# A change to a kernel

A Trainium2 kernel in Tile for eight cores. Each change is traced through the code before it is run; then its result is given, and at the end why.

## The inputs

From the reference program:

~~~python
D_MODEL = 1024
BATCH = 1
SEQ = 256
DEPTH = 2
N_A_LAYERS = DEPTH // 2
N_B_LAYERS = DEPTH - N_A_LAYERS
CONV_WIDTH = 31
CONV_CH = D_MODEL
N_HEADS = 16
N_KV_GROUPS = 4
HEADS_PER_GROUP = N_HEADS // N_KV_GROUPS
HEAD_DIM = 64
CMP_LEN = 32
CMP_STRIDE = 16
SLC_LEN = 64
SLC_TOP_N = 16
WINDOW = 512
PHI_HIDDEN = 2 * HEAD_DIM
Q_BLOCK = 64
N_BRANCH = 3
N_EXPERTS = 16
N_EXPERT_GROUPS = 4
EXPERTS_PER_GROUP = N_EXPERTS // N_EXPERT_GROUPS
TOP_K = 2
D_EXPERT = 512
EPS = 1e-6
NEG_BIG = -1e30
kernel_name = "conv_nsa_yoco_moe_trunk"
_drawn_inputs = setup_float32
def setup_float32(seed: int = 0) -> dict:
    key = jax.random.key(0)
    ks = jax.random.split(key, 32)
    nrm = jax.random.normal
    f32 = jnp.float32
    res = (2.0 * DEPTH) ** -0.5
    qg = N_HEADS * HEAD_DIM + N_BRANCH * N_HEADS
    return {
        "x": nrm(ks[0], (BATCH, SEQ, D_MODEL), f32),
        "a_norm": 1.0 + 0.01 * nrm(ks[1], (N_A_LAYERS, D_MODEL), f32),
        "a_w_in": nrm(ks[2], (N_A_LAYERS, D_MODEL, 2 * CONV_CH), f32) * D_MODEL ** -0.5,
        "a_dw": nrm(ks[3], (N_A_LAYERS, CONV_WIDTH, CONV_CH), f32) * CONV_WIDTH ** -0.5,
        "a_dw_bias": 0.01 * nrm(ks[4], (N_A_LAYERS, CONV_CH), f32),
        "a_conv_norm": 1.0 + 0.01 * nrm(ks[5], (N_A_LAYERS, CONV_CH), f32),
        "a_w_out": nrm(ks[6], (N_A_LAYERS, CONV_CH, D_MODEL), f32) * CONV_CH ** -0.5 * res,
        "kv_norm": 1.0 + 0.01 * nrm(ks[7], (D_MODEL,), f32),
        "w_kv": nrm(ks[8], (D_MODEL, 6 * N_KV_GROUPS * HEAD_DIM), f32) * D_MODEL ** -0.5,
        "cmp_pe": 0.1 * nrm(ks[9], (2, CMP_LEN, HEAD_DIM), f32),
        "phi_w1": nrm(ks[10], (2, CMP_LEN * HEAD_DIM, PHI_HIDDEN), f32) * (CMP_LEN * HEAD_DIM) ** -0.5,
        "phi_b1": 0.01 * nrm(ks[11], (2, PHI_HIDDEN), f32),
        "phi_w2": nrm(ks[12], (2, PHI_HIDDEN, HEAD_DIM), f32) * PHI_HIDDEN ** -0.5,
        "k_norm": 1.0 + 0.01 * nrm(ks[13], (N_BRANCH, HEAD_DIM), f32),
        "b_norm": 1.0 + 0.01 * nrm(ks[14], (N_B_LAYERS, D_MODEL), f32),
        "b_w_in": nrm(ks[15], (N_B_LAYERS, D_MODEL, qg), f32) * D_MODEL ** -0.5,
        "b_q_norm": 1.0 + 0.01 * nrm(ks[16], (N_B_LAYERS, HEAD_DIM), f32),
        "b_w_out": nrm(ks[17], (N_B_LAYERS, N_HEADS * HEAD_DIM, D_MODEL), f32) * (N_HEADS * HEAD_DIM) ** -0.5 * res,
        "ffn_norm": 1.0 + 0.01 * nrm(ks[18], (DEPTH, D_MODEL), f32),
        "router_w": nrm(ks[19], (D_MODEL, N_EXPERTS), f32) * D_MODEL ** -0.5,
        "router_bias": 0.01 * nrm(ks[20], (N_EXPERTS,), f32),
        "moe_w1": nrm(ks[21], (DEPTH, N_EXPERTS, D_MODEL, D_EXPERT), f32) * D_MODEL ** -0.5,
        "moe_w3": nrm(ks[22], (DEPTH, N_EXPERTS, D_MODEL, D_EXPERT), f32) * D_MODEL ** -0.5,
        "moe_w2": nrm(ks[23], (DEPTH, N_EXPERTS, D_EXPERT, D_MODEL), f32) * D_EXPERT ** -0.5 * res,
    }
def setup_float32(seed=0):
    import zlib
    import numpy as np
    out = dict(_drawn_inputs(seed))
    spreads = {}
    factors = {'a_norm': 3.574,
     'a_conv_norm': 8.0,
     'kv_norm': 7.67,
     'cmp_pe': 2.828,
     'phi_b1': 34.76,
     'k_norm': 7.781,
     'b_norm': 8.0,
     'b_q_norm': 8.0}
    for name, (base, spread) in spreads.items():
        noise = np.random.default_rng([zlib.crc32(name.encode()), seed]).standard_normal(out[name].shape)
        drawn = base * np.exp(spread * noise) if base else spread * noise
        out[name] = __import__('jax').numpy.asarray(drawn.astype(out[name].dtype))
    for name, factor in factors.items():
        out[name] = (out[name] * factor).astype(out[name].dtype)
    return out
def setup_inputs():
    return {k: jnp.asarray(v).astype(jnp.bfloat16) for k, v in setup_float32(0).items()}
~~~

## The kernel

This version passes the check below. Parts that the changes do not touch are left out, as marked.

~~~python
import numpy as np
import ml_dtypes
import concourse.bass as bass
from concourse import mybir
F32 = mybir.dt.float32
BF = mybir.dt.bfloat16
F16 = mybir.dt.float16
ALU = mybir.AluOpType
ACT = mybir.ActivationFunctionType
AX = mybir.AxisListType
ALL = ("core_a", "core_b", "hbm")
GRP = ("core_a", "core_b")
RG = [list(range(8))]
EPS = 1e-6
NEG = -1e30
GOFF = 256
CAP = 128
def input_shard_spec():
    return {
        "a_dw": (None, None, ALL),
        "a_dw_bias": (None, ALL),
        "a_conv_norm": (None, ALL),
        "a_w_out": (None, None, ALL),
        "ffn_norm": (None, ALL),
        "router_w": (ALL, None),
        "b_w_out": (None, None, ALL),
        "moe_w1": (None, GRP, None, "hbm"),
        "moe_w3": (None, GRP, None, "hbm"),
        "moe_w2": (None, GRP, "hbm", None),
    }
def _consts():
    p = np.arange(128)
    ident = np.eye(128)
    ustrict = (p[:, None] < p[None, :]).astype(np.float64)
    causal = np.where(p[None, :] <= p[:, None], 0.0, NEG)
    iota = np.broadcast_to(p[None, :], (128, 128))
    cm = np.zeros((128, 2, 16))
    for tt in range(2):
        t = tt * 128 + p
        c = np.arange(16)
        ok = (c[None, :] * 16 + 31 <= t[:, None]) & (c[None, :] < 15)
        cm[:, tt, :] = np.where(ok, 0.0, NEG)
    cb = np.concatenate([ustrict, causal, iota, cm.reshape(128, 32)], axis=1)
    per = np.zeros((8, 128, 12), np.float32)
    for c in range(8):
        for g in range(4):
            per[c, :, g] = p + GOFF * g
        per[c, :, 4] = (p >= 31).astype(np.float32)
        per[c, :, 5] = GOFF * (c // 2)
        per[c, :, 8 + c // 2] = 1.0
    return ident.astype(ml_dtypes.bfloat16), cb.astype(ml_dtypes.bfloat16), per
def kernel(tc, ins, outs):
    nc = tc.nc
    out = outs[0]
# ... lines 55 to 61 left out
    with ExitStack() as st:
# ... lines 63 to 66 left out
        def T(shape, dt, name, tag=None):
            return sb.tile(shape, dt, name=name, tag=tag or name)
        def bank(dt=F32):
            return ps.tile([128, 512 if dt == F32 else 1024], dt, name="pb", tag="pb")
        def tsc(eng, o, i, s1, op0=ALU.mult, s2=None, op1=None):
            if op1 is None:
                return eng.tensor_scalar(o, i, s1, None, op0)
            return eng.tensor_scalar(o, i, s1, s2, op0, op1)
        ET = mybir.EngineType
        WORK = (ET.Pool, ET.Activation, ET.PE, ET.DVE)
        V, S, P, G = nc.vector, nc.scalar, nc.tensor, nc.gpsimd
        def dep(later, *earlier):
            for e in earlier:
                tc.add_manual_dep(later.ins, e.ins.name,
                                  mybir.DependencyInfo(mybir.DependencyClass.Sync, mybir.DependencyReason.DATA),
                                  reason="order")
        idb = T([128, 128], BF, "idb")
        x_sb = T([128, 2, 1024], BF, "x_sb", "HT")
        xo_sb = T([128, 2, 128], BF, "xo_sb")
        cb = T([128, 416], BF, "cb")
        per = T([128, 12], F32, "per")
        vr1 = T([39, 128], BF, "vr1")
        vr2 = T([54, 128], BF, "vr2")
        rb = T([128, 16], BF, "rb")
        nv = T([128, 3, 64], BF, "nv")
        kn0 = T([16, 64], BF, "kn0")
        w_in = T([128, 8, 256], BF, "w_in")
        w_out = T([128, 8, 128], BF, "w_out")
        wr = T([128, 16], BF, "wr")
        wat = T([128, 8, 518], BF, "wat")
        bwo = T([128, 8, 128], BF, "bwo")
        phi2 = T([128, 2, 64], BF, "phi2")
        w1 = [T([128, 4, 8, 256], BF, f"w1_{l}") for l in range(2)]
        w3 = [T([128, 4, 8, 256], BF, f"w3_{l}") for l in range(2)]
        w2 = [T([128, 4, 2, 1024], BF, f"w2_{l}") for l in range(2)]
        x = ins["x"]
        dma, sdma = nc.sync.dma_start, nc.scalar.dma_start
        ones16 = T([128, 128], F16, "ones16")
        V.memset(ones16[:], 1.0)
        dum = psd.tile([128, 512], F32, name="dum")
        def warm(n):
            for _ in range(n):
                P.matmul(dum[:, 0:128], lhsT=ones16[:], rhs=ones16[:], start=True, stop=True)
        warm(24)
        awi = ins["a_w_in"][0].rearrange("(k p) n -> p k n", p=128)
        apid = nc.scalar.partition_id()
# ... lines 113 to 126 left out
        dma(out=vr2[20:52, :].rearrange("l (c d) -> l c d", c=2), in_=ins["cmp_pe"][:, :, :].rearrange("c l d -> l c d"))
        dma(out=cb[:], in_=cb_d[:, :])
        dma(out=per[:], in_=per_d[bass.ds(pid, 1), :, :].rearrange("o p n -> (o p) n"))
        dma(out=wr[:], in_=ins["router_w"][:, :])
        dma(out=rb[:], in_=ins["router_bias"][:].partition_broadcast(128))
        dma(out=w_out[:], in_=ins["a_w_out"][0].rearrange("(k p) n -> p k n", p=128))
        def moe_loads(l):
            m1 = ins["moe_w1"][l].rearrange("e (k p) h -> p e k h", p=128)
            m3 = ins["moe_w3"][l].rearrange("e (k p) h -> p e k h", p=128)
            m2 = ins["moe_w2"][l].rearrange("e (m p) n -> p e m n", p=128)
            todo = []
            for hp in range(2):
                for ww, mm in ((w1, m1), (w3, m3)):
                    for e in (2 * hp, 2 * hp + 1):
                        todo.append((ww[l][:, e], mm[:, e]))
            for e in range(4):
                todo.append((w2[l][:, e], m2[:, e]))
            return todo
        def issue(todo, n, *after):
            for _ in range(n):
                if not todo:
                    return
                o, i = todo.pop(0)
                d = dma(out=o, in_=i)
                dep(d, *after)
        ml0 = moe_loads(0)
        issue(ml0, 3)
        ident = idb[:]
        ustr, causal, iota = (cb[:, 128 * i:128 * i + 128] for i in range(3))
        cmask = cb[:, 384:416].rearrange("p (t c) -> p t c", t=2)
        mhalf = T([128, 1], F32, "mhalf")
        G.memset(mhalf[:], -0.5)
        ones = T([128, 128], BF, "ones")
# ... lines 160 to 163 left out
        for g in range(4):
            G.memset(offr[:, g:g + 5:4], float(GOFF * g))
        id16 = T([128, 128], F16, "id16")
        G.tensor_copy(id16[:], ident)
        id32 = T([128, 128], F32, "id32")
        G.tensor_copy(id32[:], ident)
        scr = T([1, 8], F32, "scr")
        def table(fn):
            S.activation(scr[:], one32[0:1, 0:8], fn)
        table(ACT.Silu)
        def ag(o, i, pat, kind="repeat"):
            with tc.collective(replica_groups=RG, shared_outs=[o], sems=1) as cc:
                (recv,) = cc.sems
                inc = cc.remote_dma_broadcast_einops(o, i, remote_sem=recv, **{kind: pat})
                cc.wait_inc(recv, inc, acquire=[o])
        def ags(*pairs):
            with tc.collective(replica_groups=RG, shared_outs=[o for o, _ in pairs], sems=len(pairs)) as cc:
                incs = [cc.remote_dma_broadcast_einops(o, i, remote_sem=r, repeat="R p f -> S p R f")
                        for (o, i), r in zip(pairs, cc.sems)]
                for (o, _), r, inc in zip(pairs, cc.sems, incs):
                    cc.wait_inc(r, inc, acquire=[o])
        def powh(dst, src):
            G.tensor_tensor(dst, src, mhalf[0:dst.shape[0], 0:1].to_broadcast(list(dst.shape)), ALU.pow)
        def rstd_of(dst, src, n, k=1.0, eng=V):
            tsc(eng, dst, src, k / n, ALU.mult, k * EPS, ALU.add)
            powh(dst, dst)
        def bcast_cols(cols, name, dt=F32):
            pb = bank()
            dg = T([128, 2, 128], dt, name)
            idd, on = (id32, one32) if dt == F32 else (id16, ones16)
            for tt in range(2):
                tsc(V, dg[:, tt, :], idd[:], cols[:, tt:tt + 1])
            for tt in range(2):
                P.matmul(pb[:, 128 * tt:128 * tt + 128], lhsT=on[:], rhs=dg[:, tt, :], start=True, stop=True)
            return pb
# ... lines 199 to 207 left out
        def x_transpose(tt):
            for kk in range(8):
                P.transpose(pts[kk // 4][:, 256 * (kk % 4) + 128 * tt:256 * (kk % 4) + 128 * tt + 128],
                            x_sb[:, tt, 128 * kk:128 * kk + 128], ident)
# ... lines 212 to 221 left out
        D = T([128, 31, 128], F16, "D", "D8")
        def diag_range(eng, a, b):
            eng.tensor_tensor(D[:, a:b, :], id16[:].unsqueeze(1).to_broadcast([128, b - a, 128]),
                              dwh[:, a:b].unsqueeze(2).to_broadcast([128, b - a, 128]), ALU.mult)
# ... lines 226 to 243 left out
        for tt in range(2):
# ... lines 245 to 262 left out
        R = T([128, 256], F32, "R")
# ... lines 264 to 285 left out
        for tt in range(2):
# ... lines 287 to 300 left out
        zT = T([128, 8, 256], F16, "zT", "OT")
        ph = bank()
        for q in range(4):
            m = V.tensor_tensor(zT[:, 2 * q:2 * q + 2, :], yT[:, 2 * q:2 * q + 2, :],
                                yrb[:].unsqueeze(1).to_broadcast([128, 2, 256]), ALU.mult)
            if q == 0:
                issue(ml0, 2, m)
            S.activation(zT[:, 2 * q:2 * q + 2, :], zT[:, 2 * q:2 * q + 2, :], ACT.Silu)
            for k in (2 * q, 2 * q + 1):
                P.matmul(ph[:, 0:256], lhsT=w_out[:, k, :], rhs=zT[:, k, :], start=(k == 0), stop=(k == 7))
        V.tensor_tensor(R[:], R[:], ph[:, 0:256], ALU.add)
        phi1 = T([128, 32, 128], BF, "phi1", "D8")
        kvr = ins["w_kv"][:, :].rearrange("(k p) (i g d) -> p k i g d", p=128, i=6, g=4)
        att = []
        for col, i in ((390, 0), (454, 1), (134, 2), (198, 4), (262, 3), (326, 5)):
            att.append((wat[:, :, col:col + 64], kvr[:, :, i, bass.ds(g_id, 1), :].rearrange("p k o d -> p k (o d)")))
        bwi = ins["b_w_in"][0].rearrange("(k p) n -> p k n", p=128)
        att1 = [(wat[:, :, 6:134], bwi[:, :, bass.ds(pid * 128, 128)]),
                (wat[:, :, 0:6], bwi[:, :, bass.ds(pid * 6 + 1024, 6)]),
                (nv[:, 0, :], ins["b_q_norm"][0, :].partition_broadcast(128)),
                (nv[:, 1, :], ins["k_norm"][1, :].partition_broadcast(128)),
                (nv[:, 2, :], ins["k_norm"][2, :].partition_broadcast(128)),
                (kn0[:], ins["k_norm"][0, :].partition_broadcast(16)),
                (phi2[:], ins["phi_w2"][:, :, :].rearrange("c h d -> h c d"))]
        att2 = [(phi1[64 * c:64 * c + 64, 8 * b:8 * b + 8], ins["phi_w1"][c].rearrange("(l d) h -> d l h", d=64)[:, 8 * b:8 * b + 8])
                for b in range(4) for c in range(2)]
        att3 = [(bwo[:], ins["b_w_out"][0].rearrange("(k p) n -> p k n", p=128))]
        Y = T([128, 8, 128], BF, "Y")
        G.memset(Y[:], 0.0)
        def moe(l, last, hook):
            sq = T([128, 256], BF, "sq")
            V.tensor_tensor(sq[:], R[:], R[:], ALU.mult)
            hgb = T([128, 256], BF, "hgb")
            S.mul(hgb[:], R[:], ffg2[:, l:l + 1])
            pl = bank()
            plv = pl[:, 0:34].rearrange("p (t e) -> p t e", t=2)
            for tt in range(2):
                P.matmul(plv[:, tt, 0:16], lhsT=R[:, 128 * tt:128 * tt + 128], rhs=wrg[:, l, :], start=True, stop=True)
            for tt in range(2):
                P.matmul(plv[:, tt, 16:17], lhsT=sq[:, 128 * tt:128 * tt + 128], rhs=ones[:, 0:1], start=True, stop=True)
            pt = bank(BF)
            for tt in range(2):
                P.transpose(pt[:, 128 * tt:128 * tt + 128], hgb[:, 128 * tt:128 * tt + 128], ident)
            lp = T([128, 34], F32, "lp")
            V.tensor_copy(lp[:], pl[:, 0:34])
            LG = T([128, 8, 34], F32, "LG")
            pay = T([128, 256], BF, "pay")
            S.copy(pay[:], pt[:, 0:256])
            GA = T([128, 8, 256], BF, "GA")
            ags((LG[:], lp[:]), (GA[:], pay[:]))
            warm(62 if last else 39)
            LGv = LG[:].rearrange("p r (t e) -> p t e r", t=2)
            ms = T([128, 2, 1], F32, "ms")
            i0 = V.tensor_reduce(ms[:], LGv[:, :, 16:17, :], AX.X, ALU.add)
            rs = T([128, 2], F32, "rs")
            rstd_of(rs[:], ms[:].rearrange("p a b -> p (a b)"), 1024, 4.0)
            hook("router", i0)
            L = T([128, 2, 16], F32, "L")
            V.tensor_reduce(L[:], LGv[:, :, 0:16, :], AX.X, ALU.add)
            th = T([128, 2, 16], F32, "th")
            for tt in range(2):
# ... lines 362 to 410 left out
            XG = T([128, 8, 128], BF, "XG")
# ... lines 412 to 419 left out
            ST = T([128, 2, 128], BF, "ST")
# ... lines 421 to 441 left out
            SA = T([128, 4, 256], BF, "SA")
# ... lines 443 to 477 left out
                def down(ems, which):
                    for em in ems:
                        for b, c0, c1 in which:
                            P.matmul(py[b][0:N, 0:c1 - c0], lhsT=act[:, em, 0:N], rhs=w2[l][:, em // 2, em % 2, c0:c1],
                                     start=(em == 0), stop=(em == 7))
# ... lines 483 to 536 left out
            YR = T([128, 8, 128], BF, "YR")
# ... lines 538 to 566 left out
        wa = wat[:].bitcast(F16)
        nq = T([128, 2, 64], F32, "nq")
        kn32 = T([16, 64], F32, "kn32")
        def hook0(where, inst):
            if where == "router":
                issue(ml0, 12, inst)
                issue(att, 8)
                issue(att2, 1)
            elif where == "post":
                table(ACT.Exp)
                for k in range(8):
                    i0 = tsc(V, wa[:, k, 134:518], wat[:, k, 134:518], kvg[:, k:k + 1])
                    if k == 0:
                        issue(att1, 20, i0)
        moe(0, False, hook0)
        ml1 = moe_loads(1)
        sq = T([128, 256], BF, "sqh")
        V.tensor_tensor(sq[:], R[:], R[:], ALU.mult)
        r16 = T([128, 256], F16, "r16")
        S.copy(r16[:], R[:])
        pq = bank()
        for tt in range(2):
            P.matmul(pq[:, tt:tt + 1], lhsT=sq[:, 128 * tt:128 * tt + 128], rhs=ones[:, 0:1], start=True, stop=True)
        hsr = T([128, 2], F32, "hsr")
        i1 = V.tensor_copy(hsr[:], pq[:, 0:2])
# ... lines 592 to 595 left out
        HT = T([128, 2, 8, 128], F16, "HTa", "HT")
        ags((hsg[:], hsr[:]), (HT[:, 0], r16[:, 0:128]), (HT[:, 1], r16[:, 128:256]))
        warm(22)
        for k in range(8):
            if k % 2 == 0:
                tsc(V, wa[:, k, 0:134], wat[:, k, 0:134], bng[:, k:k + 1])
            else:
                S.mul(wa[:, k, 0:134], wat[:, k, 0:134], bng[:, k:k + 1])
        hs = T([128, 2], F32, "hs")
        i0 = V.tensor_reduce(hs[:], hsg[:].rearrange("p r c -> p c r"), AX.X, ALU.add)
        hh = T([128, 2], F32, "hh")
        rstd_of(hh[:], hs[:], 1024, 4.0)
        eh = T([128, 2], F32, "eh")
        tsc(V, eh[:], hs[:], EPS / 1024, ALU.mult, EPS * EPS, ALU.add)
        pp = [bank(), bank()]
        qsq = T([128, 2, 4, 64], F32, "qsq")
        qs = T([128, 2, 4], F32, "qs")
        rr = T([128, 2, 4], F32, "rr")
        def project(tt):
            for k in range(8):
                P.matmul(pp[tt][:, 0:390], lhsT=HT[:, tt, k, :], rhs=wa[:, k, 0:390], start=(k == 0), stop=(k == 7))
        def rr_of(tt):
            S.activation(qsq[:, tt].rearrange("p s d -> p (s d)"), pp[tt][:, 6:262], ACT.Square)
            V.tensor_reduce(qs[:, tt, :], qsq[:, tt], AX.X, ALU.add)
            tsc(V, qs[:, tt, :], qs[:, tt, :], 1.0 / 64, ALU.mult, eh[:, tt:tt + 1], ALU.add)
            powh(rr[:, tt, :], qs[:, tt, :])
        for s in range(2):
            V.scalar_tensor_tensor(nq[:, s, :], nv[:, 1 + s, :], 0.125, nv[:, 0, :], ALU.mult, ALU.mult)
        V.scalar_tensor_tensor(kn32[:], kn0[:], 0.125, nv[0:16, 0, :], ALU.mult, ALU.mult)
        vsw = T([128, 2, 2, 65], F16, "vsw")
        G.memset(vsw[:], 1.0)
        vc = T([16, 65], F16, "vc")
        G.memset(vc[:], 1.0)
        mT = T([128, 256], BF, "mT")
        G.memset(mT[:], 0.0)
        kcd = T([16, 16], F16, "kcd")
        G.memset(kcd[:], 0.0)
        gat = T([128, 2, 6], F32, "gat")
        gv = gat[:].rearrange("p t (h b) -> p t h b", b=3)
        qk = T([128, 2, 5, 64], F16, "qk")
        qT = T([128, 256], F16, "qT")
        kT = T([128, 2, 256], F16, "kT")
        hid = T([128, 2, 15], F32, "hid")
        hq = T([128, 2, 15], F32, "hq")
        gel = T([128, 2, 15], F16, "gel")
        hrb = T([128, 256], F32, "hrb")
        kct = T([128, 256], F32, "kct")
        KB = T([128, 32, 15], F16, "KB")
        nm = [T([128, 4], BF, f"nm{tt}") for tt in range(2)]
        PT = {(h, tt): T([128, 256 * (tt + 1)], F16, f"PT{h}{tt}") for h in range(2) for tt in range(2)}
        def q_norm(tt):
            for s in range(2):
                S.mul(qk[:, tt, s, :], pp[tt][:, 6 + 64 * s:70 + 64 * s], rr[:, tt, s:s + 1])
        def k_norm(tt):
            for s, c in ((2, 2), (3, 3), (4, 2)):
                V.scalar_tensor_tensor(qk[:, tt, s, :], pp[tt][:, 6 + 64 * c:70 + 64 * c], rr[:, tt, c:c + 1],
                                       nq[:, c - 2, :], ALU.mult, ALU.mult)
        def v_gates(tt):
            S.mul(vsw[:, tt, :, 0:64], pp[tt][:, 262:390].rearrange("p (s d) -> p s d", s=2), hh[:, tt:tt + 1])
            S.activation(gat[:, tt, :], pp[tt][:, 0:6], ACT.Tanh, scale=hh[:, tt:tt + 1])
        def qk_transpose(tt):
            for j, s in enumerate((0, 2, 3)):
                P.transpose(pts[tt][:, 128 * j:128 * j + 128], qk[:, tt, s:s + 2, :].rearrange("p s d -> p (s d)"), id16[:])
        def q_evac(tt):
            S.copy(qT[:, 128 * tt:128 * tt + 128], pts[tt][:, 0:128])
        def k_evac(tt):
            V.tensor_copy(kT[:, :, 128 * tt:128 * tt + 128], pts[tt][:, 128:384].rearrange("p (s t) -> p s t", s=2))
        def scores(h, tt):
            n = 128 * (tt + 1)
            rows = slice(64 * h, 64 * h + 64)
            for b in range(2):
                P.matmul(psw[h, tt][:, n * b:n * b + n], lhsT=qT[rows, 128 * tt:128 * tt + 128],
                         rhs=kT[rows, (h + b) % 2, 0:n], start=True, stop=False)
                P.matmul(psw[h, tt][:, n * b + 128 * tt:n * b + n], lhsT=ident, rhs=causal, start=False, stop=True)
        def row_max(h, tt):
            n = 128 * (tt + 1)
            V.tensor_reduce(nm[tt][:, 2 * h:2 * h + 2], psw[h, tt][:, 0:2 * n].rearrange("p (b k) -> p b k", b=2),
                            AX.X, ALU.max, negate=True)
        def max_transpose(tt):
            P.transpose(pmt[0:4, 128 * tt:128 * tt + 128], nm[tt][:], ident)
            V.tensor_copy(mT[0:4, 128 * tt:128 * tt + 128], pmt[0:4, 128 * tt:128 * tt + 128])
        def scores_t(h, tt):
            rows = slice(64 * h, 64 * h + 64)
            tok = slice(128 * tt, 128 * tt + 128)
            for j in range(tt + 1):
                for b in range(2):
                    i = 2 * j + b
                    o = psT[h, tt][:, 128 * i:128 * i + 128]
                    P.matmul(o, lhsT=kT[rows, (h + b) % 2, 128 * j:128 * j + 128], rhs=qT[rows, tok], start=True, stop=False)
                    if j == tt:
                        P.matmul(o, lhsT=causal, rhs=ident, start=False, stop=False)
                    P.matmul(o, lhsT=ident[:, 2 * h + b:2 * h + b + 1].to_broadcast([128, 128]), rhs=mT[:, tok],
                             start=False, stop=True)
        def expo(h, tt):
            S.activation(PT[h, tt][:], psT[h, tt][:, 0:256 * (tt + 1)], ACT.Exp)
        def pv(tt):
            for h in range(2):
                for b in range(2):
                    for j in range(tt + 1):
                        i = 2 * j + b
                        P.matmul(pO[tt][:, 195 * h + 65 * (b + 1):195 * h + 65 * (b + 2)],
                                 lhsT=PT[h, tt][:, 128 * i:128 * i + 128], rhs=vsw[:, j, b, :],
                                 start=(j == 0), stop=(j == tt))
        def pv_cmp(tt):
            for h in range(2):
                j = 2 * tt + h
                P.matmul(pO[tt][:, 195 * h:195 * h + 65], lhsT=PTc[0:15, 128 * j:128 * j + 128], rhs=vc[0:15, :],
                         start=True, stop=True)
        wgt = T([128, 2, 2, 3], F32, "wgt")
        prod = T([128, 2, 3, 2, 64], F16, "prod")
        def weigh(tt, b0, b1):
            o = pO[tt][:, 0:390].rearrange("p (h b d) -> p h b d", h=2, b=3)
            w = wgt[:, tt, :, b0:b1]
            V.reciprocal(w, o[:, :, b0:b1, 64])
            V.tensor_tensor(w, w, gv[:, tt, :, b0:b1], ALU.mult)
            V.tensor_tensor(prod[:, tt, b0:b1].rearrange("p b h d -> p h b d"), o[:, :, b0:b1, 0:64],
                            w.unsqueeze(3).to_broadcast([128, 2, b1 - b0, 64]), ALU.mult)
        def o_sum(tt):
            for n, b in enumerate((1, 2, 0)):
                P.matmul(poT[tt][:, 0:128], lhsT=prod[:, tt, b].rearrange("p h d -> p (h d)"), rhs=id16[:],
                         start=(n == 0), stop=(n == 2))
        def phi_half(hf):
            for l in range(16 * hf, 16 * hf + 16):
                for c in range(2):
                    P.matmul(pj[c][:, 0:15], lhsT=phi1[64 * c:64 * c + 64, l, :], rhs=KB[64 * c:64 * c + 64, l, :],
                             start=(l == 0), stop=(l == 31))
        def kb_half(eng, hf):
            eng.tensor_tensor(KB[:, 16 * hf:16 * hf + 16, :],
                              kct[:, 16 * hf:16 * hf + 240].rearrange("p (i l) -> p l i", l=16),
                              peT[:, 16 * hf:16 * hf + 16].unsqueeze(2).to_broadcast([128, 16, 15]), ALU.add)
        project(0)
        rr_of(0)
        project(1)
        rr_of(1)
        ph = bank()
        dg = T([128, 2, 128], F16, "dgp")
        for tt in range(2):
            tsc(V, dg[:, tt, :], id16[:], hh[:, tt:tt + 1])
        for tt in range(2):
            P.matmul(ph[:, 128 * tt:128 * tt + 128], lhsT=ones16[:], rhs=dg[:, tt, :], start=True, stop=True)
        for tt in range(2):
            for k in range(8):
                P.matmul(ph[:, 256 + 128 * tt:384 + 128 * tt], lhsT=wa[:, k, 390:518], rhs=HT[:, tt, k, :],
                         start=(k == 0), stop=(k == 7))
        S.copy(hrb[:], ph[:, 0:256])
        q_norm(0)
        k_norm(0)
        v_gates(0)
        v_gates(1)
        pts = [bank(F16)]
        psw = {(0, 0): bank(), (1, 0): bank()}
        pts.append(bank(F16))
        psw[0, 1], psw[1, 1] = bank(), bank()
        pj = [bank(), bank()]
        qk_transpose(0)
        q_evac(0)
        V.scalar_tensor_tensor(kct[:], ph[:, 256:512], 2.0, hrb[:], ALU.mult, ALU.mult)
        k_evac(0)
        kb_half(V, 0)
        kb_half(G, 1)
        scores(0, 0)
        scores(1, 0)
        q_norm(1)
        k_norm(1)
        phi_half(0)
        qk_transpose(1)
        q_evac(1)
        k_evac(1)
        row_max(0, 0)
        row_max(1, 0)
        scores(0, 1)
        scores(1, 1)
        phi_half(1)
        pmt = bank(BF)
        max_transpose(0)
        row_max(0, 1)
        psT = {(h, tt): bank() for tt in range(2) for h in range(2)}
        scores_t(0, 0)
        scores_t(1, 0)
        for c in range(2):
            S.activation(hq[:, c, :], pj[c][:, 0:15], ACT.Square, bias=b1T[:, c:c + 1])
        for c in range(2):
            tsc(V, hid[:, c, :], pj[c][:, 0:15], b1T[:, c:c + 1], ALU.add)
        tsc(V, hq[:], hq[:], 0.044715, ALU.mult, 1.0, ALU.add)
        V.tensor_tensor(hq[:], hq[:], hid[:], ALU.mult)
        S.activation(hq[:], hq[:], ACT.Tanh, scale=0.7978845608028654)
        expo(0, 0)
        row_max(1, 1)
        V.scalar_tensor_tensor(gel[:], hq[:], 1.0, hid[:], ALU.add, ALU.mult)
        pk = bank()
        for c in range(2):
            P.matmul(pk[0:15, 64 * c:64 * c + 64], lhsT=gel[:, c, :], rhs=phi2[:, c, :], start=True, stop=True)
        max_transpose(1)
        scores_t(0, 1)
        scores_t(1, 1)
        kcs = T([16, 1], F32, "kcs")
        kcj = T([16, 64], F32, "kcj")
        kcn = T([16, 2, 64], F16, "kcn")
        S.activation(kcj[0:15, :], pk[0:15, 0:64], ACT.Square, scale=0.5, accum_out=kcs[0:15, :])
        rstd_of(kcs[0:15, :], kcs[0:15, :], 64, eng=G)
        expo(1, 0)
        S.mul(vc[0:15, 0:64], pk[0:15, 64:128], 0.25)
        for s in range(2):
            V.scalar_tensor_tensor(kcn[0:15, s, :], pk[0:15, 0:64], 0.5, kn32[0:15, :], ALU.mult, ALU.mult)
        tsc(V, gat[:], gat[:], 1.0, ALU.add)
        tsc(V, gv[:, 0, :, 0], gv[:, 0, :, 0], per[:, 4:5])
        tsc(V, kcd[0:15, 0:15], id16[0:15, 0:15], kcs[0:15, :])
        pkc = bank()
        P.matmul(pkc[:, 0:16], lhsT=kcn[0:15].rearrange("p s d -> p (s d)"), rhs=kcd[0:15, :], start=True, stop=True)
        kcT = T([128, 16], F16, "kcT")
        V.tensor_copy(kcT[:], pkc[:, 0:16])
        expo(0, 1)
        expo(1, 1)
        psc = [bank(), bank()]
        pO = [bank()]
        pv(0)
        for tt in range(2):
            for h in range(2):
                o = psc[h][:, 16 * tt:16 * tt + 16]
                P.matmul(o, lhsT=qT[64 * h:64 * h + 64, 128 * tt:128 * tt + 128],
                         rhs=kcT[64 * h:64 * h + 64, :], start=True, stop=False)
                P.matmul(o, lhsT=ident, rhs=cmask[:, tt, :], start=False, stop=True)
        cm4 = T([128, 2, 2], F32, "cm4")
        Pc = T([128, 4, 16], F32, "Pc")
        pc4 = Pc[:].rearrange("p (t h) c -> p t h c", h=2)
        for h in range(2):
            V.tensor_reduce(cm4[:, h, :], psc[h][:, 0:32].rearrange("p (t c) -> p t c", t=2), AX.X, ALU.max)
        for h in range(2):
            V.tensor_tensor(pc4[:, :, h, :], psc[h][:, 0:32].rearrange("p (t c) -> p t c", t=2),
                            cm4[:, h, :].unsqueeze(2).to_broadcast([128, 2, 16]), ALU.subtract)
        Pc16 = T([128, 4, 16], F16, "Pc16")
        S.activation(Pc16[:], Pc[:], ACT.Exp)
        weigh(0, 1, 3)
        pO.append(bank())
        pv(1)
        ptc = bank(F16)
        for j in range(4):
            P.transpose(ptc[0:16, 128 * j:128 * j + 128], Pc16[:, j, :], id16[:])
        PTc = T([16, 512], F16, "PTc")
        S.copy(PTc[:], ptc[0:16, 0:512])
        weigh(1, 1, 3)
        pv_cmp(0)
        pv_cmp(1)
        oT = T([128, 256], F16, "oT")
        poT = [bank(), bank()]
        for tt in range(2):
            weigh(tt, 0, 1)
            o_sum(tt)
            S.copy(oT[:, 128 * tt:128 * tt + 128], poT[tt][:, 0:128])
        table(ACT.Silu)
        OT = T([128, 2, 8, 128], F16, "OT")
        ags((OT[:, 0], oT[:, 0:128]), (OT[:, 1], oT[:, 128:256]))
        warm(24)
        for tt in range(2):
            pf = bank()
# ... lines 851 to 854 left out
            V.tensor_tensor(R[:, 128 * tt:128 * tt + 128], R[:, 128 * tt:128 * tt + 128], pf[:, 0:128], ALU.add)
        def hook1(where, inst):
            if where == "router":
                issue(ml1, 12, inst)
        moe(1, True, hook1)
~~~

## The check

Each version is built for the chip and then run in the instruction-level simulator with its race detector on. The run must end, and the outputs must be finite and agree with the reference within bounds. A version can fail by a data race, a semaphore race, a deadlock, NaN or inf, wrong values, a read of memory that it has not written, or a refusal by the build. The simulator fills memory that was never written with NaN and refuses most reads of bytes that still belong to an earlier tile. Tile gives a tile its slot at its first write; tiles of one tag take their slots in the order in which the code first writes them, while other ready work may be reordered; a deadlock over slots is found when the kernel is built.

## Change 1, to the kernel above

~~~diff
--- before.py
+++ after.py
@@ -34,20 +34,21 @@
     ustrict = (p[:, None] < p[None, :]).astype(np.float64)
     causal = np.where(p[None, :] <= p[:, None], 0.0, NEG)
     iota = np.broadcast_to(p[None, :], (128, 128))
-    cm = np.zeros((128, 2, 16))
+    cm = np.zeros((128, 2, 2, 32))
     for tt in range(2):
         t = tt * 128 + p
-        c = np.arange(16)
+        c = np.arange(32)
         ok = (c[None, :] * 16 + 31 <= t[:, None]) & (c[None, :] < 15)
-        cm[:, tt, :] = np.where(ok, 0.0, NEG)
-    cb = np.concatenate([ustrict, causal, iota, cm.reshape(128, 32)], axis=1)
-    per = np.zeros((8, 128, 12), np.float32)
+        cm[:, tt] = np.where(ok, 0.0, NEG)[:, None, :]
+    cb = np.concatenate([ustrict, causal, iota, cm.reshape(128, 128)], axis=1)
+    per = np.zeros((8, 128, 16), np.float32)
     for c in range(8):
         for g in range(4):
             per[c, :, g] = p + GOFF * g
         per[c, :, 4] = (p >= 31).astype(np.float32)
         per[c, :, 5] = GOFF * (c // 2)
         per[c, :, 8 + c // 2] = 1.0
+        per[c, p, 12 + p // 32] = np.where(p % 32 < 15, 0.25, 0.0)
     return ident.astype(ml_dtypes.bfloat16), cb.astype(ml_dtypes.bfloat16), per
 def kernel(tc, ins, outs):
     nc = tc.nc
@@ -83,8 +84,8 @@
         idb = T([128, 128], BF, "idb")
         x_sb = T([128, 2, 1024], BF, "x_sb", "HT")
         xo_sb = T([128, 2, 128], BF, "xo_sb")
-        cb = T([128, 416], BF, "cb")
-        per = T([128, 12], F32, "per")
+        cb = T([128, 512], BF, "cb")
+        per = T([128, 16], F32, "per")
         vr1 = T([39, 128], BF, "vr1")
         vr2 = T([54, 128], BF, "vr2")
         rb = T([128, 16], BF, "rb")
@@ -153,7 +154,7 @@
         issue(ml0, 3)
         ident = idb[:]
         ustr, causal, iota = (cb[:, 128 * i:128 * i + 128] for i in range(3))
-        cmask = cb[:, 384:416].rearrange("p (t c) -> p t c", t=2)
+        cmask = cb[:, 384:512].rearrange("p (t c) -> p t c", t=2)
         mhalf = T([128, 1], F32, "mhalf")
         G.memset(mhalf[:], -0.5)
         ones = T([128, 128], BF, "ones")
@@ -327,6 +328,18 @@
         att3 = [(bwo[:], ins["b_w_out"][0].rearrange("(k p) n -> p k n", p=128))]
         Y = T([128, 8, 128], BF, "Y")
         G.memset(Y[:], 0.0)
+        vsw = T([128, 2, 2, 65], F16, "vsw")
+        G.memset(vsw[:], 1.0)
+        vblk = T([128, 4, 65], F16, "vblk")
+        tsc(G, vblk[:, :, 64], per[:, 12:16], 4.0)
+        mT = T([128, 256], BF, "mT")
+        G.memset(mT[:], 0.0)
+        kcd = T([16, 16], F16, "kcd")
+        G.memset(kcd[:], 0.0)
+        kcT = T([128, 2, 32], F16, "kcT")
+        G.memset(kcT[:], 0.0)
+        gel = T([128, 2, 4, 32], F16, "gel")
+        G.memset(gel[:], 0.0)
         def moe(l, last, hook):
             sq = T([128, 256], BF, "sq")
             V.tensor_tensor(sq[:], R[:], R[:], ALU.mult)
@@ -606,30 +619,25 @@
         hh = T([128, 2], F32, "hh")
         rstd_of(hh[:], hs[:], 1024, 4.0)
         eh = T([128, 2], F32, "eh")
-        tsc(V, eh[:], hs[:], EPS / 1024, ALU.mult, EPS * EPS, ALU.add)
+        tsc(V, eh[:], hs[:], 64 * EPS / 1024, ALU.mult, 64 * EPS * EPS, ALU.add)
         pp = [bank(), bank()]
-        qsq = T([128, 2, 4, 64], F32, "qsq")
+        qsq = T([128, 2, 4, 65], F32, "qsq")
+        V.tensor_copy(qsq[:, :, :, 64], eh[:].unsqueeze(2).to_broadcast([128, 2, 4]))
         qs = T([128, 2, 4], F32, "qs")
         rr = T([128, 2, 4], F32, "rr")
         def project(tt):
             for k in range(8):
                 P.matmul(pp[tt][:, 0:390], lhsT=HT[:, tt, k, :], rhs=wa[:, k, 0:390], start=(k == 0), stop=(k == 7))
         def rr_of(tt):
-            S.activation(qsq[:, tt].rearrange("p s d -> p (s d)"), pp[tt][:, 6:262], ACT.Square)
+            S.activation(qsq[:, tt, :, 0:64], pp[tt][:, 6:262].rearrange("p (s d) -> p s d", s=4), ACT.Square)
             V.tensor_reduce(qs[:, tt, :], qsq[:, tt], AX.X, ALU.add)
-            tsc(V, qs[:, tt, :], qs[:, tt, :], 1.0 / 64, ALU.mult, eh[:, tt:tt + 1], ALU.add)
             powh(rr[:, tt, :], qs[:, tt, :])
         for s in range(2):
-            V.scalar_tensor_tensor(nq[:, s, :], nv[:, 1 + s, :], 0.125, nv[:, 0, :], ALU.mult, ALU.mult)
-        V.scalar_tensor_tensor(kn32[:], kn0[:], 0.125, nv[0:16, 0, :], ALU.mult, ALU.mult)
-        vsw = T([128, 2, 2, 65], F16, "vsw")
-        G.memset(vsw[:], 1.0)
-        vc = T([16, 65], F16, "vc")
-        G.memset(vc[:], 1.0)
-        mT = T([128, 256], BF, "mT")
-        G.memset(mT[:], 0.0)
-        kcd = T([16, 16], F16, "kcd")
-        G.memset(kcd[:], 0.0)
+            V.scalar_tensor_tensor(nq[:, s, :], nv[:, 1 + s, :], 8.0, nv[:, 0, :], ALU.mult, ALU.mult)
+        V.tensor_tensor(kn32[:], kn0[:], nv[0:16, 0, :], ALU.mult)
+        dg = T([128, 2, 128], F16, "dgp")
+        for tt in range(2):
+            tsc(V, dg[:, tt, :], id16[:], hh[:, tt:tt + 1])
         gat = T([128, 2, 6], F32, "gat")
         gv = gat[:].rearrange("p t (h b) -> p t h b", b=3)
         qk = T([128, 2, 5, 64], F16, "qk")
@@ -637,7 +645,6 @@
         kT = T([128, 2, 256], F16, "kT")
         hid = T([128, 2, 15], F32, "hid")
         hq = T([128, 2, 15], F32, "hq")
-        gel = T([128, 2, 15], F16, "gel")
         hrb = T([128, 256], F32, "hrb")
         kct = T([128, 256], F32, "kct")
         KB = T([128, 32, 15], F16, "KB")
@@ -650,8 +657,9 @@
             for s, c in ((2, 2), (3, 3), (4, 2)):
                 V.scalar_tensor_tensor(qk[:, tt, s, :], pp[tt][:, 6 + 64 * c:70 + 64 * c], rr[:, tt, c:c + 1],
                                        nq[:, c - 2, :], ALU.mult, ALU.mult)
-        def v_gates(tt):
+        def v_evac(tt):
             S.mul(vsw[:, tt, :, 0:64], pp[tt][:, 262:390].rearrange("p (s d) -> p s d", s=2), hh[:, tt:tt + 1])
+        def gates(tt):
             S.activation(gat[:, tt, :], pp[tt][:, 0:6], ACT.Tanh, scale=hh[:, tt:tt + 1])
         def qk_transpose(tt):
             for j, s in enumerate((0, 2, 3)):
@@ -673,7 +681,7 @@
                             AX.X, ALU.max, negate=True)
         def max_transpose(tt):
             P.transpose(pmt[0:4, 128 * tt:128 * tt + 128], nm[tt][:], ident)
-            V.tensor_copy(mT[0:4, 128 * tt:128 * tt + 128], pmt[0:4, 128 * tt:128 * tt + 128])
+            S.copy(mT[0:4, 128 * tt:128 * tt + 128], pmt[0:4, 128 * tt:128 * tt + 128])
         def scores_t(h, tt):
             rows = slice(64 * h, 64 * h + 64)
             tok = slice(128 * tt, 128 * tt + 128)
@@ -693,27 +701,18 @@
                 for b in range(2):
                     for j in range(tt + 1):
                         i = 2 * j + b
-                        P.matmul(pO[tt][:, 195 * h + 65 * (b + 1):195 * h + 65 * (b + 2)],
-                                 lhsT=PT[h, tt][:, 128 * i:128 * i + 128], rhs=vsw[:, j, b, :],
-                                 start=(j == 0), stop=(j == tt))
-        def pv_cmp(tt):
-            for h in range(2):
-                j = 2 * tt + h
-                P.matmul(pO[tt][:, 195 * h:195 * h + 65], lhsT=PTc[0:15, 128 * j:128 * j + 128], rhs=vc[0:15, :],
-                         start=True, stop=True)
-        wgt = T([128, 2, 2, 3], F32, "wgt")
-        prod = T([128, 2, 3, 2, 64], F16, "prod")
-        def weigh(tt, b0, b1):
-            o = pO[tt][:, 0:390].rearrange("p (h b d) -> p h b d", h=2, b=3)
-            w = wgt[:, tt, :, b0:b1]
-            V.reciprocal(w, o[:, :, b0:b1, 64])
-            V.tensor_tensor(w, w, gv[:, tt, :, b0:b1], ALU.mult)
-            V.tensor_tensor(prod[:, tt, b0:b1].rearrange("p b h d -> p h b d"), o[:, :, b0:b1, 0:64],
-                            w.unsqueeze(3).to_broadcast([128, 2, b1 - b0, 64]), ALU.mult)
-        def o_sum(tt):
-            for n, b in enumerate((1, 2, 0)):
-                P.matmul(poT[tt][:, 0:128], lhsT=prod[:, tt, b].rearrange("p h d -> p (h d)"), rhs=id16[:],
-                         start=(n == 0), stop=(n == 2))
+                        P.matmul(pO[tt][:, 130 * h + 65 * b:130 * h + 65 * b + 65], lhsT=PT[h, tt][:, 128 * i:128 * i + 128],
+                                 rhs=vsw[:, j, b, :], start=(j == 0), stop=(j == tt))
+        wgt = T([128, 2, 2, 2], F32, "wgt")
+        wgc = T([128, 2, 2], F32, "wgc")
+        prod = T([128, 2, 2, 2, 64], F16, "prod")
+        proc = T([128, 2, 2, 64], F16, "proc")
+        def weigh(tt):
+            o = pO[tt][:, 0:260].rearrange("p (h b d) -> p h b d", h=2, b=2)
+            V.reciprocal(wgt[:, tt], o[:, :, :, 64])
+            V.tensor_tensor(wgt[:, tt], wgt[:, tt], gv[:, tt, :, 1:3], ALU.mult)
+            V.tensor_tensor(prod[:, tt].rearrange("p b h d -> p h b d"), o[:, :, :, 0:64],
+                            wgt[:, tt].unsqueeze(3).to_broadcast([128, 2, 2, 64]), ALU.mult)
         def phi_half(hf):
             for l in range(16 * hf, 16 * hf + 16):
                 for c in range(2):
@@ -725,122 +724,126 @@
                               peT[:, 16 * hf:16 * hf + 16].unsqueeze(2).to_broadcast([128, 16, 15]), ALU.add)
         project(0)
         rr_of(0)
+        phr = bank()
+        for tt in range(2):
+            P.matmul(phr[:, 128 * tt:128 * tt + 128], lhsT=ones16[:], rhs=dg[:, tt, :], start=True, stop=True)
+        S.copy(hrb[:], phr[:, 0:256])
         project(1)
         rr_of(1)
-        ph = bank()
-        dg = T([128, 2, 128], F16, "dgp")
-        for tt in range(2):
-            tsc(V, dg[:, tt, :], id16[:], hh[:, tt:tt + 1])
-        for tt in range(2):
-            P.matmul(ph[:, 128 * tt:128 * tt + 128], lhsT=ones16[:], rhs=dg[:, tt, :], start=True, stop=True)
+        pcv = bank()
         for tt in range(2):
             for k in range(8):
-                P.matmul(ph[:, 256 + 128 * tt:384 + 128 * tt], lhsT=wa[:, k, 390:518], rhs=HT[:, tt, k, :],
+                P.matmul(pcv[:, 128 * tt:128 * tt + 128], lhsT=wa[:, k, 390:518], rhs=HT[:, tt, k, :],
                          start=(k == 0), stop=(k == 7))
-        S.copy(hrb[:], ph[:, 0:256])
         q_norm(0)
         k_norm(0)
-        v_gates(0)
-        v_gates(1)
+        v_evac(0)
+        gates(0)
+        v_evac(1)
         pts = [bank(F16)]
         psw = {(0, 0): bank(), (1, 0): bank()}
         pts.append(bank(F16))
+        pj = [bank(), bank()]
         psw[0, 1], psw[1, 1] = bank(), bank()
-        pj = [bank(), bank()]
+        warm(6)
         qk_transpose(0)
+        V.scalar_tensor_tensor(kct[:], pcv[:, 0:256], 2.0, hrb[:], ALU.mult, ALU.mult)
         q_evac(0)
-        V.scalar_tensor_tensor(kct[:], ph[:, 256:512], 2.0, hrb[:], ALU.mult, ALU.mult)
         k_evac(0)
         kb_half(V, 0)
         kb_half(G, 1)
+        warm(5)
         scores(0, 0)
         scores(1, 0)
         q_norm(1)
+        gates(1)
         k_norm(1)
-        phi_half(0)
         qk_transpose(1)
+        row_max(0, 0)
+        row_max(1, 0)
         q_evac(1)
         k_evac(1)
-        row_max(0, 0)
-        row_max(1, 0)
-        scores(0, 1)
-        scores(1, 1)
+        phi_half(0)
         phi_half(1)
         pmt = bank(BF)
-        max_transpose(0)
-        row_max(0, 1)
-        psT = {(h, tt): bank() for tt in range(2) for h in range(2)}
-        scores_t(0, 0)
-        scores_t(1, 0)
+        psT = {(0, 0): bank(), (1, 0): bank()}
         for c in range(2):
             S.activation(hq[:, c, :], pj[c][:, 0:15], ACT.Square, bias=b1T[:, c:c + 1])
         for c in range(2):
             tsc(V, hid[:, c, :], pj[c][:, 0:15], b1T[:, c:c + 1], ALU.add)
+        max_transpose(0)
+        scores(0, 1)
+        scores(1, 1)
         tsc(V, hq[:], hq[:], 0.044715, ALU.mult, 1.0, ALU.add)
         V.tensor_tensor(hq[:], hq[:], hid[:], ALU.mult)
         S.activation(hq[:], hq[:], ACT.Tanh, scale=0.7978845608028654)
+        row_max(0, 1)
+        V.scalar_tensor_tensor(gel[:, 0, 0, 0:15], hq[:, 0, :], 1.0, hid[:, 0, :], ALU.add, ALU.mult)
+        V.scalar_tensor_tensor(gel[:, 1, :, 0:15], hq[:, 1, :].unsqueeze(1).to_broadcast([128, 4, 15]), 1.0,
+                               hid[:, 1, :].unsqueeze(1).to_broadcast([128, 4, 15]), ALU.add, ALU.mult)
+        row_max(1, 1)
+        scores_t(0, 0)
         expo(0, 0)
-        row_max(1, 1)
-        V.scalar_tensor_tensor(gel[:], hq[:], 1.0, hid[:], ALU.add, ALU.mult)
         pk = bank()
-        for c in range(2):
-            P.matmul(pk[0:15, 64 * c:64 * c + 64], lhsT=gel[:, c, :], rhs=phi2[:, c, :], start=True, stop=True)
-        max_transpose(1)
-        scores_t(0, 1)
-        scores_t(1, 1)
+        P.matmul(pk[0:15, 0:64], lhsT=gel[:, 0, 0, 0:15], rhs=phi2[:, 0, :], start=True, stop=True)
+        P.matmul(pk[:, 64:128], lhsT=gel[:, 1].rearrange("p j c -> p (j c)"), rhs=phi2[:, 1, :], start=True, stop=True)
+        scores_t(1, 0)
         kcs = T([16, 1], F32, "kcs")
         kcj = T([16, 64], F32, "kcj")
         kcn = T([16, 2, 64], F16, "kcn")
         S.activation(kcj[0:15, :], pk[0:15, 0:64], ACT.Square, scale=0.5, accum_out=kcs[0:15, :])
         rstd_of(kcs[0:15, :], kcs[0:15, :], 64, eng=G)
         expo(1, 0)
-        S.mul(vc[0:15, 0:64], pk[0:15, 64:128], 0.25)
         for s in range(2):
             V.scalar_tensor_tensor(kcn[0:15, s, :], pk[0:15, 0:64], 0.5, kn32[0:15, :], ALU.mult, ALU.mult)
-        tsc(V, gat[:], gat[:], 1.0, ALU.add)
-        tsc(V, gv[:, 0, :, 0], gv[:, 0, :, 0], per[:, 4:5])
+        max_transpose(1)
+        psT[0, 1], psT[1, 1] = bank(), bank()
+        scores_t(0, 1)
+        V.tensor_tensor(vblk[:, :, 0:64], pk[:, 64:128].unsqueeze(1).to_broadcast([128, 4, 64]),
+                        per[:, 12:16].unsqueeze(2).to_broadcast([128, 4, 64]), ALU.mult)
         tsc(V, kcd[0:15, 0:15], id16[0:15, 0:15], kcs[0:15, :])
         pkc = bank()
         P.matmul(pkc[:, 0:16], lhsT=kcn[0:15].rearrange("p s d -> p (s d)"), rhs=kcd[0:15, :], start=True, stop=True)
-        kcT = T([128, 16], F16, "kcT")
-        V.tensor_copy(kcT[:], pkc[:, 0:16])
+        scores_t(1, 1)
+        for h in range(2):
+            V.tensor_copy(kcT[64 * h:64 * h + 64, h, 0:16], pkc[64 * h:64 * h + 64, 0:16])
+        tsc(V, gat[:], gat[:], 1.0, ALU.add)
+        tsc(V, gv[:, 0, :, 0], gv[:, 0, :, 0], per[:, 4:5])
         expo(0, 1)
         expo(1, 1)
-        psc = [bank(), bank()]
-        pO = [bank()]
+        psc = bank()
+        for tt in range(2):
+            P.matmul(psc[:, 64 * tt:64 * tt + 64], lhsT=qT[:, 128 * tt:128 * tt + 128],
+                     rhs=kcT[:].rearrange("p h c -> p (h c)"), start=True, stop=False)
+            P.matmul(psc[:, 64 * tt:64 * tt + 64], lhsT=ident, rhs=cmask[:, tt, :], start=False, stop=True)
+        pO = [bank(), bank()]
         pv(0)
-        for tt in range(2):
-            for h in range(2):
-                o = psc[h][:, 16 * tt:16 * tt + 16]
-                P.matmul(o, lhsT=qT[64 * h:64 * h + 64, 128 * tt:128 * tt + 128],
-                         rhs=kcT[64 * h:64 * h + 64, :], start=True, stop=False)
-                P.matmul(o, lhsT=ident, rhs=cmask[:, tt, :], start=False, stop=True)
-        cm4 = T([128, 2, 2], F32, "cm4")
-        Pc = T([128, 4, 16], F32, "Pc")
-        pc4 = Pc[:].rearrange("p (t h) c -> p t h c", h=2)
-        for h in range(2):
-            V.tensor_reduce(cm4[:, h, :], psc[h][:, 0:32].rearrange("p (t c) -> p t c", t=2), AX.X, ALU.max)
-        for h in range(2):
-            V.tensor_tensor(pc4[:, :, h, :], psc[h][:, 0:32].rearrange("p (t c) -> p t c", t=2),
-                            cm4[:, h, :].unsqueeze(2).to_broadcast([128, 2, 16]), ALU.subtract)
-        Pc16 = T([128, 4, 16], F16, "Pc16")
+        cm4 = T([128, 4], F32, "cm4")
+        Pc = T([128, 4, 32], F32, "Pc")
+        psv = psc[:, 0:128].rearrange("p (j c) -> p j c", j=4)
+        V.tensor_reduce(cm4[:], psv, AX.X, ALU.max)
+        V.tensor_tensor(Pc[:], psv, cm4[:].unsqueeze(2).to_broadcast([128, 4, 32]), ALU.subtract)
+        Pc16 = T([128, 4, 32], F16, "Pc16")
         S.activation(Pc16[:], Pc[:], ACT.Exp)
-        weigh(0, 1, 3)
-        pO.append(bank())
+        weigh(0)
+        ptc = bank(F16)
+        P.transpose(ptc[:, 0:128], Pc16[:].rearrange("p j c -> p (j c)"), id16[:])
+        PTc = T([128, 128], F16, "PTc")
+        S.copy(PTc[:], ptc[:, 0:128])
         pv(1)
-        ptc = bank(F16)
-        for j in range(4):
-            P.transpose(ptc[0:16, 128 * j:128 * j + 128], Pc16[:, j, :], id16[:])
-        PTc = T([16, 512], F16, "PTc")
-        S.copy(PTc[:], ptc[0:16, 0:512])
-        weigh(1, 1, 3)
-        pv_cmp(0)
-        pv_cmp(1)
+        pOc = bank()
+        P.matmul(pOc[:, 0:260], lhsT=PTc[:], rhs=vblk[:].rearrange("p j d -> p (j d)"), start=True, stop=True)
+        oc = pOc[:, 0:260].rearrange("p (t h d) -> p t h d", t=2, h=2)
+        V.reciprocal(wgc[:], oc[:, :, :, 64])
+        V.tensor_tensor(wgc[:], wgc[:], gv[:, :, :, 0], ALU.mult)
+        V.tensor_tensor(proc[:], oc[:, :, :, 0:64], wgc[:].unsqueeze(3).to_broadcast([128, 2, 2, 64]), ALU.mult)
+        weigh(1)
         oT = T([128, 256], F16, "oT")
         poT = [bank(), bank()]
         for tt in range(2):
-            weigh(tt, 0, 1)
-            o_sum(tt)
+            P.matmul(poT[tt][:, 0:128], lhsT=prod[:, tt, 0].rearrange("p h d -> p (h d)"), rhs=id16[:], start=True, stop=False)
+            P.matmul(poT[tt][:, 0:128], lhsT=prod[:, tt, 1].rearrange("p h d -> p (h d)"), rhs=id16[:], start=False, stop=False)
+            P.matmul(poT[tt][:, 0:128], lhsT=proc[:, tt].rearrange("p h d -> p (h d)"), rhs=id16[:], start=False, stop=True)
             S.copy(oT[:, 128 * tt:128 * tt + 128], poT[tt][:, 0:128])
         table(ACT.Silu)
         OT = T([128, 2, 8, 128], F16, "OT")
~~~

### Trace

1. Hunks in order.
 - `_consts`: `cm` becomes (128,2,2,32), `cb` 512 columns, `per` 16 columns with a block selector in 12..15.
 - Tiles `cb`, `per`; `cmask = cb[:, 384:512]`.
 - Before `moe`: `vsw`, `mT`, `kcd` moved up; `vblk`, `kcT`, `gel` new or enlarged, filled on Pool.
 - `eh` times 64, `qsq` gains column 64, `nq` and `kn32` rescaled, `dg` moved up.
 - `v_gates` split; the `mT` copy goes to ScalarE; `pv`, `weigh` cover two branches; `pv_cmp`, `o_sum`, `vc` go.
 - Main sequence: banks `phr`, `pcv`, one `psc`, `pOc`; reordered scores, phi and transposes; `warm(6)`, `warm(5)`.

2. Constants. `cm[:, tt]` has shape (128,2,32) and receives (128,1,32), a legal broadcast. 384+128 = 512 matches the tile. `per[c, p, 12 + p // 32]` writes 128 elements: p=0 gives column 12 value 0.25, p=15 gives 0, p=40 (40%32=8) gives column 13 value 0.25, p=127 gives 0. The other entries stay 0. The creation of `cb_d` and `per_d` is in left-out lines; nothing printed fixes their width.

3. Is every new tile written before it is read? `vblk[:, :, 64]` is [128,4] and equals 4·`per[:, 12:16]`, so 1 or 0; `per` is DMA-loaded earlier. `vblk[:, :, 0:64]` is written from `pk` before `pOc`. `gel` is zeroed in full, then `gel[:, 0, 0, 0:15]` and `gel[:, 1, :, 0:15]` are overwritten. `kcT` is zeroed, then `kcT[64h:64h+64, h, 0:16]` is filled. All are SBUF tiles, so Pool is legal. The writers precede the readers in code and Tile orders them across engines.

4. Are the score scales unchanged? The old `rr` is (S/64 + eh)^-0.5. The new one reduces 65 columns, S + 64·eh, so `rr` is one eighth. q·k was rr²·0.125; now (rr/8)(rr/8)·8 = rr²/8. The compressed path was rr·0.125 with `kn32` at 0.125; now rr/8 with `kn32` at 1. Both agree. `qsq[:, :, :, 64]` is [128,2,4] and gets `eh` broadcast to that shape; the Square writes only 0:64, so all 65 columns are defined. Fp16 range: keys grow eightfold to about 62 times a normalised value, hundreds at most, far below 65504. Range closes.

5. Does `pk` survive its second matmul? The first writes rows 0:15, columns 0:64 and stops; the second, with `start=True`, writes all 128 rows of columns 64:128. The Trainium skill's PSUM page states that `first_mm` clears bits and not data in the bank, and nothing accumulates onto the first result afterwards. Row 32j+c of columns 64:128 holds value c for block j; rows with c≥15 are zero because `gel` is zero there. The multiply by `per` reads one PSUM and one SBUF tensor on VectorE, which is legal.

6. Compressed scores. For tt=0, `psc[:, 0:64]` is `qT` (K=128) times `kcT` flattened to 64 columns. Column 32h+c contracts only rows 64h..64h+63 because the other half is zero. Row group h of `pkc` is the s=h copy in `kcn`, both equal. `pkc` column 15 is zero from `kcd`. For tt=1 the start clears bits of the closed tt=0 group only. Mask width 64 matches.

7. Could a fully masked row give NaN? For token 0 every column is about -1e30, the maximum equals it, the differences are 0, exp is 1 in 32 columns. The denominator sums only the 15 selected rows: 15. Its gate is zeroed by `per[:, 4:5]` for p<31 at tt=0. For token 31 column 0 survives, so the denominator is at least about 1. The reciprocal stays finite.

8. Output indices. `Pc16` flattens to (j c) with j = 2tt+h; its transpose is [128,128]. `pOc[:, 65j:65j+65]` sums rows 32j..32j+31 only, since `vblk` is zero elsewhere; 4·65 = 260 columns fit a bank. The `oc` view t,h,d matches j. In `pv`, h=1,b=1 ends at 130+65+65 = 260. `weigh` pairs b=0,1 with `gv[..., 1:3]`. The three `poT` matmuls have flags start, middle, stop. Layout holds.

9. Can the PSUM slots deadlock? The pool size is in a left-out line; eight banks less `dum` leave at most seven. First-write order: `pp0, phr, pp1, pcv, pts0, psw00, psw10` fill seven. `pts1` needs a release: `phr` is free after `hrb`, `pp0` after `gates(0)`. `pj0`, `pj1` use the other of those, `pcv` after `kct`, `pts0` after its two evacuations, or `pp1` after `k_norm(1)`. By `pmt`, all readers of `pts0`, `pp1`, `pcv` stand earlier in code. Then `psw01`, `psw11` follow, with `psw00`, `psw10`, `pts1` released by `row_max` and the evacuations.

10. Next: `psT00, pk, psT10` with `pmt, psw01, psw11` make six once `pj0`, `pj1` are read by `hq` and `hid`. `psT01` is written after `max_transpose(1)`, whose inputs need both `row_max(.,1)`, already issued. Then `pkc, psT11`: at worst `psT00, psT10, psT01, pk, pkc, psT11`, six. `psc, pO0, ptc, pO1, pOc, poT` each follow earlier expo, copy or reciprocal readers. No reader needs a later tile first, so no cycle appears.

11. Does splitting or moving drop an ordering? `hrb` is copied from `phr` before `kct` reads it; `dg` needs only `hh`. `max_transpose(0)` now copies on ScalarE, and `mT` rows 4..127 were zeroed before `moe`. `scores_t(0,0)` follows it. `gat` gets both `gates` before the +1 and before `weigh`. `KB` halves from VectorE and Pool precede `phi_half`. `warm` writes only `dum`. Bank conflicts between PE and readers remain under Tile's tracking, all tiles being ordinary.

12. Leftover names: `vc`, `v_gates`, `pv_cmp`, `o_sum` have no printed reference left. `kcT` copies start at partitions 0 and 64 on both sides. Space grows by under 2 KiB per partition against shrinking `PTc` and `prod`; the total cannot be formed.

13. Weighing: the riskiest new access is the 128-row read `pk[:, 64:128]` feeding `vblk`; the full `G.memset(gel[:], 0.0)` and the 128-column `lhsT` close it. The seven-bank walk also closes. The left-out constant declarations and pool sizes remain. The forecast is a pass.

Verdict before the run: it passes the check (chance of passing: 83 in 100).

### Result

The version passed the check.

## Why change 1 passed

A near version was refused by the build:

~~~text
AssertionError: scalar_tensor_tensor: in0 lowers to [[30, 128], [15, 2], [0, 4], [1, 15]], which has 3 free dimensions of more than one element; the compiler back end takes at most two besides the partition dimension (contiguous dimensions merge: slice or rearrange the operand so that they do, or issue one scalar_tensor_tensor per outer index) (the compiler back end: "ScalarTensorTensor instruction requires 2D or 3D inputs")
~~~

From that version to this one:

~~~diff
--- before.py
+++ after.py
@@ -779,6 +779,7 @@
         S.activation(hq[:], hq[:], ACT.Tanh, scale=0.7978845608028654)
         row_max(0, 1)
-        V.scalar_tensor_tensor(gel[:, :, :, 0:15], hq[:].unsqueeze(2).to_broadcast([128, 2, 4, 15]), 1.0,
-                               hid[:].unsqueeze(2).to_broadcast([128, 2, 4, 15]), ALU.add, ALU.mult)
+        V.scalar_tensor_tensor(gel[:, 0, 0, 0:15], hq[:, 0, :], 1.0, hid[:, 0, :], ALU.add, ALU.mult)
+        V.scalar_tensor_tensor(gel[:, 1, :, 0:15], hq[:, 1, :].unsqueeze(1).to_broadcast([128, 4, 15]), 1.0,
+                               hid[:, 1, :].unsqueeze(1).to_broadcast([128, 4, 15]), ALU.add, ALU.mult)
         row_max(1, 1)
         scores_t(0, 0)
~~~

The easiest place to break is the write of `gel`. The build rule, stated by the near version's message, is that a `scalar_tensor_tensor` operand may have at most two free dimensions of more than one element.

The near version wrote both halves at once. Its `hq[:].unsqueeze(2).to_broadcast([128, 2, 4, 15])` lowers to `[[30, 128], [15, 2], [0, 4], [1, 15]]`: counts 2, 4 and 15, where step 0 does not merge with its neighbours.

Here `gel[:, 0, 0, 0:15]` with `hq[:, 0, :]` and `hid[:, 0, :]` has one free dimension of 15. `gel[:, 1, :, 0:15]` has two, 4 and 15, and so do the broadcast `hq[:, 1, :]` and `hid[:, 1, :]`.

Writing only block 0 of half 0 loses nothing, because the first `pk` matmul reads `gel[:, 0, 0, 0:15]`. The second reads all of `gel[:, 1]`, whose columns 15 to 31 of each block stay zero from `G.memset(gel[:], 0.0)`.

The kernel before the change used `gel[:]`, `hq[:]` and `hid[:]` whole: their dimensions 2 and 15 are contiguous and merge into one free dimension of 30.

The trace in hindsight. The forecast was right, but the deciding rule was never tested: no step counts the free dimensions of a `scalar_tensor_tensor` operand. Step 3 takes up the two `gel` writes only for who writes the bytes, and step 5 relies on their zeros; both readings hold, 15 live rows of 32 in each block. 

Step 9 rests on the left-out PSUM pool size, step 2 on left-out constant declarations, and step 12 leaves the space total unformed. The pass settles these doubts for the build and the simulator: the constants load, the slots suffice and the space fits. A run on the chip is not run.

To carry over. When a `scalar_tensor_tensor` is widened with a broadcast, lower each operand to its step and count pairs and count the free dimensions above one element that do not merge. The message allows at most two besides the partition dimension.
